# Two-layer differential-attention transformer with pooling branch, dense and expert feed-forward

A Trainium2 kernel in raw Bass, and a series of changes to it. Each change is traced through the code, then its result is given.

The kernel runs two layers over 256 prompt tokens and 8 sample tokens, held transposed in `xT` with 264 columns. Each layer has a modulated norm, differential attention with a paged cache for the samples, a pooling branch and a merge; layer 0 then has a dense feed-forward and layer 1 has eight routed experts. Weights come as pages through an 18-slot ring, with three more slots for the experts, and the tensor engine counts each consumed page in `pages_used`. Each engine runs its own instruction queue over eight shared PSUM banks and one SBUF area that is laid out anew for each phase. All order between queues comes from semaphores whose counts grow over the whole program, and `Step` makes the vector engine wait for its own instruction.

## The inputs

The reference program's inputs, by name, type and shape:

~~~text
x_prompt: float32 [1, 256, 1024]
x_sample: float32 [8, 1, 1024]
c_prompt: float32 [1, 1024]
c_sample: float32 [8, 1024]
cache_k: float32 [2, 20, 128, 4, 2, 64]
cache_v: float32 [2, 20, 128, 4, 128]
state_pool: float32 [2, 8, 15, 512]
page_table: int32 [8, 2]
rel_bias: float32 [32, 4]
w_ada: float32 [2, 1024, 6144]
b_ada: float32 [2, 6144]
g_mix: float32 [2, 1024]
g_ffn: float32 [2, 1024]
w_in: float32 [2, 1024, 4096]
q_norm: float32 [2, 2, 64]
k_norm: float32 [2, 2, 64]
diff_lambda: float32 [2, 4, 64]
subln: float32 [2, 128]
w_pool: float32 [2, 4, 128, 128]
pool_scale: float32 [2, 512]
w_branch: float32 [2, 1024, 1024]
w_out: float32 [2, 1024, 1024]
w_ff_gate: float32 [1, 1024, 2816]
w_ff_up: float32 [1, 1024, 2816]
w_ff_down: float32 [1, 2816, 1024]
w_router: float32 [1, 1024, 8]
w_exp_gate: float32 [1, 8, 1024, 3584]
w_exp_up: float32 [1, 8, 1024, 3584]
w_exp_down: float32 [1, 8, 3584, 1024]
~~~

## The kernel

This version passes the check below. Parts that the changes do not touch are left out, as marked.

~~~python
from collections import namedtuple
from contextlib import ExitStack
import numpy as np
import concourse.bass as bass
from concourse import mybir
F32 = mybir.dt.float32
I32 = mybir.dt.int32
ALU = mybir.AluOpType
ACT = mybir.ActivationFunctionType
AX = mybir.AxisListType
P = 128
LAYERS = 2
D = 1024
DC = D // P
S = 256
NS = 8
T = S + NS
NC = 1 + NS
H = 4
HD = 64
QC = 4
ZC = 16
GC = 16
EPS = 1e-6
WINDOWS = (2, 4, 8, 16)
BUF = 15
PAGE = 128
PAGES = 2
PHYS = 20
PAST = PAGE * PAGES
BUCKETS, MAXDIST = 32, 128
FF = 2816
FE = 3584
E = 8
CAP = 96
BODY = 7
BODIES = FE // P // BODY
FF_GROUPS = (6, 6, 5, 5)
RING = 18
ERING = 3 * BODY
SCALE = HD ** -0.5
LAM_INIT = [0.8 - 0.6 * float(np.exp(-0.3 * l)) for l in range(LAYERS)]
MASKED = -1.0e30
KV_RING = 4
WL = 384
_SIZES = [("ident", 128), ("halves", 128), ("ones", 128), ("before", 128), ("onehot_w", WL), ("onehot_s", PAST + 1),
          ("comb_a", 32), ("comb_b", 32), ("slot", CAP), ("first", 8), ("valid", 3), ("pick", NS * P), ("inv", 64)]
CO = {}
# ... lines 49 to 52 left out
CW = _at
def bucket(n):
    half = BUCKETS // 2
    if n < half:
        return n
    return min(BUCKETS - 1, half + int(np.log(n / half) / np.log(MAXDIST / half) * (BUCKETS - half) + 1e-9))
def constants():
    c = np.zeros((P, CW), np.float32)
    def put(name, a):
        c[:a.shape[0], CO[name][0]:CO[name][0] + a.shape[1]] = a
# ... lines 63 to 81 left out
    put("slot", np.tile(np.arange(CAP), (P, 1)))
    put("first", np.tile(np.arange(8, 0, -1), (P, 1)))
# ... lines 84 to 90 left out
    put("inv", np.tile(i.reshape(1, 64), (P, 1)))
    return c
class Step:
    def __init__(self, engine, sem):
        self.engine, self.sem, self.n = engine, sem, 0
    def __call__(self, instruction):
        self.n += 1
        instruction.then_inc(self.sem, 1)
        self.engine.wait_ge(self.sem, self.n)
def build(nc, A, O, const_in):
    ctx = ExitStack()
    with ctx:
        def sb(name, shape, dt=F32):
            return ctx.enter_context(nc.sbuf_tensor(name, shape, dt))
        def sem(name):
            return ctx.enter_context(nc.semaphore(name))
        bank = [ctx.enter_context(nc.psum_tensor(f"bank{i}", [P, 512], F32)) for i in range(8)]
# ... lines 108 to 124 left out
        zero = sb("zero", [P, 1])
        zeros = sb("zeros", [P, 4 * CAP], mybir.dt.bfloat16)
        root = sb("root", [P, 2, T])
        inv = sb("inv", [P, T])
        w_pool = sb("w_pool", [P, H, P])
        w_route = sb("w_route", [P, DC, E])
        table = sb("table", [1, NS * PAGES], I32)
        AREA = 22250
        area = sb("area", [P, AREA])
        def layout(parts, at=0):
            out = {}
            for name, shape in parts:
                n = int(np.prod(shape[1:]))
                v = area[0:shape[0], at:at + n]
                if len(shape) == 3:
                    v = v.rearrange("p (a b) -> p a b", a=shape[1])
                elif len(shape) == 4:
                    v = v.rearrange("p (a b c) -> p a b c", a=shape[1], b=shape[2])
                out[name] = v
                at += n
            assert at <= AREA, at
            return out
        def const(name, rows=P):
            return cst[0:rows, CO[name][0]:CO[name][1]]
        ident, ones, halves, before = const("ident"), const("ones"), const("halves"), const("before")
        inv_count = const("inv").rearrange("p (g t) -> p g t", g=H)
        PRO = layout([("x_tok", [P, 2, D]), ("xs_tok", [NS, D]), ("c_tok", [NC, D]), ("c_act", [NC, D]),
# ... lines 152 to 155 left out
        ATT = layout([("q_raw", [P, H, T]), ("qz", [P, 2, H, S]), ("q_s", [P, H, NS]), ("kT", [P, H, T]),
# ... lines 157 to 166 left out
        FFN = layout([("extra", [P, 3, D]), ("silu", [P, BODY, T]), ("act", [P, BODY, T]), ("fT", [P, DC, T]),
# ... lines 168 to 171 left out
                      ("count", [P, E]), ("tmp_s", [P, DC, NS])])
        y_out = layout([("y_out", [P, 3, D])])["y_out"]
        count_i = sb("count_i", [P, E], I32)
        extra = FFN["extra"]
        def slot(s):
            if s < RING:
                return ring[:, s, :, :]
            return extra[:, s - RING, :].rearrange("p (c n) -> p c n", c=DC)
        bias_dram = nc.dram_tensor("bias_rows", [P, H * WL], F32, kind="Internal").ap()
        names = """inputs_in tokens_in page_in_cache pages_used silu_c c_mm c_out x_mm x_out vec_mm vec_out wide_ready bias_mm bias_out
                 bias_wrote bias_in lam_exp lam_ready state_mm state_out ada_mm mod_out square_out sum_mm root_out h_ready
                 z_mm z_out gate_out qk_square qk_sum_mm qk_root qk_ready qs_mm ks_ready spread_mm raw_ready
                 v_mm v_out k_mm k_out vs_mm vs_out us_mm us_out score_mm score_out top_ready exp_out a_ready a_mm aT_out
                 av_mm o_out raw_s_mm raw_s_out top_s_ready exp_s_out prob_s_ready a_s_mm a_s_out av_s_mm o_s_out
                 o_square o_sum_mm o_root o_ready d_ready pool_mm y_ready branch_mm branch_out merged out_mm x_new
                 gate_mm up_mm silu_out act_out y_mm y_added n_mm f_zero f_ready h_tok_mm h_tok_out route_mm logits_out
                 sel_ready rank_mm routed got_ready h_got_mm h_got_out put_mm put_out yT_mm yT_out y_tok_mm y_tok_out
                 put_y_mm f_added expert_done cmb_wide_ready cmb_mm cmb_out final_mm final_out stored dve_step act_step
                 kv_used w_pool_in pooled cur_ready got_one act_raw exp_two v_out_u""".split()
        s = namedtuple("Semaphores", names)(*[sem(name) for name in names])
        page_in = [sem(f"page_in_{i}") for i in range(ERING)]
        kv_in = [sem(f"kv_in_{i}") for i in range(KV_RING)]
        block = ctx.enter_context(nc.Block())
        INPUTS = 16 * 11
        LAYER_PAGES = 48 + 32 + 8 + 8
        FF_PAGES = 3 * FF // P
        DENSE_CHUNKS = FF // P
        STRAIGHT = LAYERS * LAYER_PAGES + FF_PAGES
        assert FF_PAGES % RING == FF_PAGES - 3 * RING and (LAYER_PAGES + FF_PAGES) % RING == 0
        landed = [16 * len(range(i, STRAIGHT, RING)) for i in range(RING)] + [0] * 3
        eslot = [(STRAIGHT + i) % RING for i in range(RING)] + [RING, RING + 1, RING + 2]
        def cols(w, j):
            return w[:, j * P:(j + 1) * P].rearrange("(c p) n -> p c n", p=P)
# ... lines 205 to 224 left out
        def layer_page(l):
            return l * (LAYER_PAGES + FF_PAGES)
        def experts(dve, step, f, act_t, silu):
            F = FFN
# ... lines 229 to 240 left out
            def at(j):
                return m[:, :, j:j + 1]
            def choose(j, one):
                step(dve.tensor_reduce(at(j), logit, AX.X, ALU.max))
                step(dve.tensor_tensor(key, logit, at(j).to_broadcast([P, 3, E]), ALU.is_equal))
                step(dve.tensor_tensor(key, key, order, ALU.mult))
                step(dve.tensor_reduce(at(2), key, AX.X, ALU.max))
                step(dve.tensor_tensor(one, key, at(2).to_broadcast([P, 3, E]), ALU.is_equal))
# ... lines 249 to 252 left out
            dve.tensor_copy(at(3), at(2)).then_inc(s.logits_out, 1)
            dve.wait_ge(s.exp_two, 1)
            step(dve.tensor_scalar(at(2), at(3), 1.0, None, ALU.add))
            step(dve.reciprocal(at(0), at(2)))
# ... lines 257 to 270 left out
            with dve.Fori(0, E) as e:
                count = dve.value_load(count_i[0:1, bass.ds(e, 1)], min_val=0, max_val=T)
                cur = F["cur"]
                for i, src in enumerate(("rank", "sel", "wt")):
                    dve.tensor_copy(cur[:, :, i:i + 1], F[src][:, :, bass.ds(e, 1)]).then_inc(s.cur_ready, 1)
                with dve.If(count < CAP + 1):
                    dve.wait_ge(s.cur_ready, e * 3 + 3)
                    for i in range(3):
                        dve.tensor_scalar(F["got"][:, i, :], const("slot"), cur[:, i, 0:1], cur[:, i, 1:2],
                                          ALU.is_equal, ALU.mult).then_inc(s.got_one, 1)
                    dve.wait_ge(s.got_one, e * 3 + 3)
                    dve.tensor_tensor(F["got_w"], F["got"], cur[:, :, 2:3].to_broadcast([P, 3, CAP]), ALU.mult).then_inc(s.got_ready, 1)
                    dve.wait_ge(s.got_ready, e + 1)
                    for half in range(2):
                        dve.wait_ge(s.h_got_mm, e * 2 + half + 1)
                        dve.tensor_copy(F["h_got"][:, 4 * half:4 * half + 4, :],
                                        bank[6 + half][:, 0:4 * CAP].rearrange("p (c n) -> p c n", c=4)).then_inc(s.h_got_out, 1)
                    dve.wait_ge(s.put_mm, e + 1)
                    dve.tensor_copy(F["put"], bank[4][0:CAP, 0:T]).then_inc(s.put_out, 1)
                with dve.Else():
                    dve.wait_ge(s.cur_ready, e * 3 + 3)
                    dve.tensor_copy(F["cmb_wide"], cur[:, :, 2:3].to_broadcast([P, 3, P])).then_inc(s.got_ready, 1)
                    dve.wait_ge(s.got_ready, e + 1)
                    dve.wait_ge(s.act_out, e * (BODIES * BODY) + DENSE_CHUNKS)
                    dve.wait_ge(s.put_mm, e + 1)
                    dve.tensor_copy(F["cmb"], bank[6][:, 0:T]).then_inc(s.put_out, 1)
                    dve.wait_ge(s.put_out, e + 1)
                    dve.sem_inc(s.h_got_out, 2)
                    dve.sem_inc(s.got_one, 3)
                with dve.Fori(0, BODIES) as b:
                    n = e * BODIES + b
                    k = n * BODY + DENSE_CHUNKS
                    adds = n * DC + len(FF_GROUPS) * DC
                    with dve.If(count < CAP + 1):
                        dve.wait_ge(s.pages_used, n * ERING + STRAIGHT)
                        for c in range(BODY):
                            dve.wait_ge(s.silu_out, k + (c + 1))
                            dve.wait_ge(s.pages_used, n * ERING + (STRAIGHT + 2 * c + 2))
                            dve.tensor_tensor(act_t[:, c, 0:CAP], bank[2 + c % 2][:, 0:CAP], silu[:, c, 0:CAP],
                                              ALU.mult).then_inc(s.act_out, 1)
                        dve.sem_inc(s.y_added, DC)
                        dve.sem_inc(s.act_raw, BODY)
                    with dve.Else():
                        dve.wait_ge(s.pages_used, n * ERING + STRAIGHT)
                        for c in range(BODY):
                            dve.wait_ge(s.silu_out, k + (c + 1))
                            dve.wait_ge(s.pages_used, n * ERING + (STRAIGHT + 2 * c + 2))
                            dve.tensor_tensor(act_t[:, c, :], bank[2 + c % 2][:, 0:T], silu[:, c, :], ALU.mult).then_inc(s.act_raw, 1)
                            dve.wait_ge(s.act_raw, n * BODY + (c + 1))
                            dve.tensor_tensor(act_t[:, c, :], act_t[:, c, :], F["cmb"], ALU.mult).then_inc(s.act_out, 1)
                        for j in range(DC):
                            if j < DC - 1:
                                dve.wait_ge(s.y_mm, n * (DC - 1) + (len(FF_GROUPS) * (DC - 1) + j + 1))
                            else:
                                dve.wait_ge(s.pages_used, n * ERING + (STRAIGHT + ERING))
                            dve.wait_ge(s.y_added, adds + j)
                            dve.wait_ge(s.f_added, e * DC + 1)
                            dve.tensor_tensor(f[:, j, :], bank[4 + j % 4][:, 0:T], f[:, j, :], ALU.add).then_inc(s.y_added, 1)
                with dve.If(count < CAP + 1):
                    for half in range(2):
                        dve.wait_ge(s.pages_used, e * (BODIES * ERING) + (STRAIGHT + BODIES * ERING))
                        dve.tensor_copy(F["y"][:, 4 * half:4 * half + 4, :],
                                        bank[4 + half][:, 0:4 * CAP].rearrange("p (c n) -> p c n", c=4)).then_inc(s.yT_out, 1)
# ... lines 334 to 411 left out
                def load(src, i, n):
                    if n >= KV_RING:
                        pool.wait_ge(s.kv_used, n - KV_RING + 1)
                    pool.dma_start(ATT["kv"][:, n % KV_RING, :], src).then_inc(kv_in[n % KV_RING], 16)
# ... lines 416 to 444 left out
        def _(act):
# ... lines 446 to 455 left out
            def norm(n):
                act.wait_ge(s.x_new, DC * n) if n else act.wait_ge(s.x_out, DC)
                act.activation(sq[:, :, :], xT[:, :, :], ACT.Square).then_inc(s.square_out, 1)
                act.wait_ge(s.sum_mm, n + 1)
                if n:
                    act.wait_ge(s.h_ready, DC * n)
                if n % 2:
                    act.wait_ge(s.o_ready, 2 * (n + 1))
                act.activation(root[:, 0, :], bank[1][:, 0:T], ACT.Sqrt, bias=eps[:, 0:1], scale=1.0 / D).then_inc(s.root_out, 1)
            for l in range(LAYERS):
# ... lines 466 to 509 left out
                for h in range(H):
                    if h >= 2:
                        act.wait_ge(s.o_sum_mm, 4 * l + h - 1)
                    act.activation(ATT["o_sq"][:, h % 2, :], oT[:, h, :], ACT.Square).then_inc(s.o_square, 1)
                for h in range(H):
                    act.wait_ge(s.o_sum_mm, 4 * l + h + 1)
                    if h >= 2:
                        act.wait_ge(s.o_ready, 4 * l + h - 1)
                    act.activation(root[:, h % 2, :], bank[4 + h % 2][:, 0:T], ACT.Sqrt, bias=eps[:, 0:1],
                                   scale=1.0 / P).then_inc(s.o_root, 1)
                for g in range(H):
                    act.wait_ge(s.pool_mm, 4 * l + g + 1)
                    act.activation(ATT["yT"][:, g, :], bank[g % 2][:, 0:T], ACT.Identity, bias=zero[:, 0:1],
                                   scale=vecT[:, 128 + 4 * l + g:129 + 4 * l + g]).then_inc(s.y_ready, 1)
                norm(2 * l + 1)
                if l == 0:
                    k, at = 0, LAYER_PAGES
                    for n in FF_GROUPS:
                        for c in range(n):
                            act.wait_ge(s.pages_used, at + 2 * c + 1)
                            if c == 0:
                                act.wait_ge(s.act_out, k) if k else act.wait_ge(s.pooled, 1)
                            act.activation(FFN["silu"][:, c, :], bank[c % 2][:, 0:T], ACT.Silu).then_inc(s.silu_out, 1)
                            k += 1
                        at += 3 * n
                else:
                    act.wait_ge(s.pooled, LAYERS)
                    act.wait_ge(s.logits_out, 1)
                    act.activation(FFN["max"][:, :, 3:4], FFN["max"][:, :, 3:4], ACT.Exp).then_inc(s.exp_two, 1)
                    act.wait_ge(s.routed, 1)
                    with act.Fori(0, E) as e:
                        count = act.value_load(count_i[0:1, bass.ds(e, 1)], min_val=0, max_val=T)
                        with act.Fori(0, BODIES) as b:
                            k = (e * BODIES + b) * BODY
                            with act.If(count < CAP + 1):
                                for c in range(BODY):
                                    act.wait_ge(s.pages_used, (e * BODIES + b) * ERING + (STRAIGHT + 2 * c + 1))
                                    if c == 0:
                                        act.wait_ge(s.act_out, k + DENSE_CHUNKS)
                                    act.activation(FFN["silu"][:, c, 0:CAP], bank[c % 2][:, 0:CAP], ACT.Silu).then_inc(s.silu_out, 1)
                            with act.Else():
                                for c in range(BODY):
                                    act.wait_ge(s.pages_used, (e * BODIES + b) * ERING + (STRAIGHT + 2 * c + 1))
                                    if c == 0:
                                        act.wait_ge(s.act_out, k + DENSE_CHUNKS)
                                    act.activation(FFN["silu"][:, c, :], bank[c % 2][:, 0:T], ACT.Silu).then_inc(s.silu_out, 1)
        @block.tensor
        def _(pe):
            used = [0]
            def page():
                i = used[0] % RING
                pe.wait_ge(page_in[i], 16 * (used[0] // RING + 1))
                used[0] += 1
                return slot(i)
            def column(out, w, x):
                for c in range(DC):
                    mm = pe.matmul(out, w[:, c, :], x[:, c, :], start=(c == 0), stop=(c == DC - 1))
                mm.then_inc(s.pages_used, 1)
            pe.wait_ge(s.inputs_in, INPUTS)
            pe.wait_ge(s.tokens_in, 16 * 6)
            pe.transpose(bank[0][:, 0:112], PRO["vec_a"], ident[0:112, 0:112])
# ... lines 571 to 599 left out
            def modulation(b, n):
                for j in range(n):
                    column(bank[b][:, NC * j:NC * j + NC], page(), cT)
            def sums(n):
                pe.wait_ge(s.square_out, n + 1)
                for c in range(DC):
                    mm = pe.matmul(bank[1][:, 0:T], ones, sq[:, c, :], start=(c == 0), stop=(c == DC - 1))
                mm.then_inc(s.sum_mm, 1)
            for l in range(LAYERS):
# ... lines 609 to 654 left out
                def by_tokens(b, src, i):
                    for h in range(H):
                        t = pe.transpose(bank[b][:, h * P:(h + 1) * P], src[:, h, i * P:(i + 1) * P], ident)
                    return t
# ... lines 659 to 662 left out
                by_tokens(7, ATT["kT"], 1).then_inc(s.k_mm, 1)
                def score(n):
                    h, i = n // 2, n % 2
                    w = P * (i + 1)
                    if n < 4:
                        pe.wait_ge(s.gate_out, GC * l + 12 + n + 1)
                    else:
                        pe.wait_ge(s.score_out, 8 * l + n - 3)
                    for m in range(2):
                        mm = pe.matmul(bank[2 + n % 4][:, m * S:m * S + w], ATT["qz"][:, m, h, i * P:(i + 1) * P],
                                       ATT["kT"][:, h, 0:w], start=True, stop=True)
                    mm.then_inc(s.score_mm, 1)
# ... lines 675 to 680 left out
                pe.wait_ge(s.v_out, 2 * l + 2)
                pe.wait_ge(s.v_out_u, l + 1)
                for g in range(H):
                    t = pe.transpose(bank[1][0:23, g * P:(g + 1) * P], ATT["u_last"][:, g, :], ident)
                t.then_inc(s.us_mm, 1)
                pe.wait_ge(s.k_out, 2 * l + 1)
                for j in range(PAGES):
                    pe.transpose(bank[6][0:64, j * P:(j + 1) * P], ATT["raw_s"][:, j, :], ident)
                pe.matmul(bank[6][0:64, PAST:PAST + 1], ATT["new_d"].rearrange("p a b -> p (a b)"), ones[0:NS, 0:1],
                          start=True, stop=True).then_inc(s.raw_s_mm, 1)
                def turn(h):
                    if h == 0:
                        pe.wait_ge(s.vs_out, l + 1)
                    elif h == 1:
                        pe.wait_ge(s.us_out, l + 1)
                    else:
                        pe.wait_ge(s.aT_out, 4 * l + h - 1)
                    pe.wait_ge(s.a_ready, 8 * l + 2 * h + 2)
                    for at, (i, kb) in enumerate(((0, 0), (1, 0), (1, 1))):
                        t = pe.transpose(bank[h % 2][:, at * P:(at + 1) * P], ATT["a"][:, i, kb * P:(kb + 1) * P], ident)
                    t.then_inc(s.a_mm, 1)
                def output(h):
                    if h == 0:
                        pe.wait_ge(s.raw_s_out, l + 1)
                    else:
                        pe.wait_ge(s.o_out, 4 * l + h)
                    pe.wait_ge(s.aT_out, 4 * l + h + 1)
                    pe.matmul(bank[6][:, 0:S], ATT["v_tok"][:, 0, h * P:(h + 1) * P], ATT["aT"][:, h % 2, 0:S],
                              start=True, stop=False, skip_group_check=True)
                    pe.matmul(bank[6][:, P:S], ATT["v_tok"][:, 1, h * P:(h + 1) * P], ATT["aT"][:, h % 2, S:S + P],
                              start=False, stop=True, skip_group_check=True).then_inc(s.av_mm, 1)
                turn(0)
                pe.wait_ge(s.k_out, 2 * l + 2)
                modulation(7, 32)
                score(4)
                score(5); turn(1); output(0)
                score(6); turn(2); output(1)
                score(7); turn(3); output(2); output(3)
                pe.wait_ge(s.prob_s_ready, l + 1)
                pe.wait_ge(s.score_out, 8 * (l + 1))
                for j in range(PAGES):
                    pe.matmul(bank[2][:, 32 * j:32 * j + 32], ATT["prob_s"][:, j * P:(j + 1) * P], comb_m[:, :],
                              start=True, stop=True)
                pe.matmul(bank[2][:, 64:96], ATT["new_wide"], comb_m[:, :], start=True, stop=True).then_inc(s.a_s_mm, 1)
                pe.wait_ge(s.a_s_out, l + 1)
                for i in range(NS * PAGES):
                    b, j = i // PAGES, i % PAGES
                    n = 2 * NS * PAGES * l + NS * PAGES + i
                    pe.wait_ge(kv_in[n % KV_RING], 16 * (n // KV_RING + 1))
                    for h in range(H):
                        mm = pe.matmul(bank[3][:, 32 * j + h * NS + b:32 * j + h * NS + b + 1],
                                       ATT["kv"][:, n % KV_RING, h * P:(h + 1) * P],
                                       ATT["a_s"][:, 32 * j + h * NS + b:32 * j + h * NS + b + 1],
                                       start=True, stop=True)
                    mm.then_inc(s.kv_used, 1)
                for h in range(H):
                    pe.wait_ge(s.o_square, 4 * l + h + 1)
                    if h >= 2:
                        pe.wait_ge(s.o_root, 4 * l + h - 1)
                    pe.matmul(bank[4 + h % 2][:, 0:T], ones, ATT["o_sq"][:, h % 2, :], start=True, stop=True).then_inc(s.o_sum_mm, 1)
                for g in range(H):
                    if g == 0:
                        pe.wait_ge(s.w_pool_in, 16 * (l + 1))
                        pe.wait_ge(s.d_ready, l + 1)
                        pe.wait_ge(s.aT_out, 4 * (l + 1))
                    if g >= 2:
                        pe.wait_ge(s.y_ready, 4 * l + g - 1)
                    pe.matmul(bank[g % 2][:, 0:T], w_pool[:, g, :], ATT["yT"][:, g, :], start=True, stop=True).then_inc(s.pool_mm, 1)
                pe.wait_ge(s.y_ready, 4 * (l + 1))
                pe.wait_ge(s.o_ready, 4 * (l + 1))
                pe.wait_ge(s.o_s_out, l + 1)
                for j in range(8):
                    if j >= 2:
                        pe.wait_ge(s.branch_out, 8 * l + j - 1)
                    w = page()
                    for half, x in ((0, oT), (1, ATT["yT"])):
                        for c in range(H):
                            mm = pe.matmul(bank[2 + 2 * (j % 2) + half][:, 0:T], w[:, 4 * half + c, :], x[:, c, :],
                                           start=(c == 0), stop=(c == H - 1))
                    mm.then_inc(s.pages_used, 1)
                out_bank = (0, 1, 6)
                pe.wait_ge(s.mod_out, 2 * l + 2)
                for j in range(8):
                    if j >= 3:
                        pe.wait_ge(s.x_new, 2 * DC * l + j - 2)
                    w = page()
                    for c in range(DC):
                        if j == 0:
                            pe.wait_ge(s.branch_out, 8 * l + c + 1)
                        mm = pe.matmul(bank[out_bank[j % 3]][:, 0:T], w[:, c, :], hT[:, c, :], start=(c == 0), stop=(c == DC - 1))
                    mm.then_inc(s.pages_used, 1)
                pe.wait_ge(s.x_new, 2 * DC * l + DC)
                sums(2 * l + 1)
                pe.wait_ge(s.h_ready, 2 * DC * (l + 1))
                def gate_up(c, k, w, x, n):
                    for half, read in ((0, s.silu_out), (1, s.act_out)):
                        if c >= 2 or not isinstance(k, int) or k:
                            pe.wait_ge(read, k + max(c - 1, 0))
                        column(bank[2 * half + c % 2][:, 0:n], w(2 * c + half), x)
# ... lines 780 to 859 left out
                    def w(i):
                        at = eslot[i]
                        pe.wait_ge(page_in[at], n * 16 + (landed[at] + 16))
                        return slot(at)
# ... lines 864 to 904 left out
        def _(dve):
            step = Step(dve, s.dve_step)
            def wide(v, shape):
                return v.to_broadcast(list(shape))
# ... lines 909 to 921 left out
            dve.tensor_reduce(lam[:, :], PRO["lam_prod"], AX.X, ALU.add).then_inc(s.lam_ready, 1)
            dve.wait_ge(s.vec_mm, 1)
            dve.tensor_copy(vecT[:, :], bank[0][:, 0:142]).then_inc(s.vec_out, 1)
            dve.wait_ge(s.vec_out, 1)
            for l in range(LAYERS):
                step(dve.tensor_scalar(sub_gain[:, l:l + 1], vecT[:, 136 + l:137 + l], 1.0 - LAM_INIT[l], None, ALU.mult))
            dve.wait_ge(s.c_mm, 1)
            dve.tensor_copy(cT[:, :, :], bank[1][:, 0:DC * NC].rearrange("p (c n) -> p c n", c=DC)).then_inc(s.c_out, 1)
            for c in range(DC):
                dve.wait_ge(s.x_mm, c + 1)
                dve.tensor_copy(xT[:, c, :], bank[2 + c % 4][:, 0:T]).then_inc(s.x_out, 1)
            for h in range(H):
                dve.wait_ge(s.bias_mm, h + 1)
                dve.tensor_copy(PRO["bias_row"][:, h, :], bank[6 + h % 2][:, 0:WL]).then_inc(s.bias_out, 1)
            dve.wait_ge(s.bias_mm, H + 1)
            dve.tensor_copy(bias_s[:, :], bank[1][0:64, 0:PAST + 1]).then_inc(s.bias_out, 1)
            dve.wait_ge(s.lam_exp, 1)
            for l in range(LAYERS):
# ... lines 940 to 946 left out
                    if g < H - 1:
                        step(r)
                    else:
                        r.then_inc(s.state_out, 1)
            dve.wait_ge(s.state_out, LAYERS)
            def norm(l, which):
                n = 2 * l + which
                sh, sc = mod[:, 24 * which:24 * which + 8, :], mod[:, 24 * which + 8:24 * which + 16, :]
                g = vecT[:, (96, 112)[which] + 8 * l:(96, 112)[which] + 8 * l + 8]
                if n:
                    dve.wait_ge(s.h_ready, DC * n)
                if which:
                    dve.wait_ge(s.o_ready, H * (l + 1))
                step(dve.scalar_tensor_tensor(out=gain[:, :, :], in0=sc, scalar=1.0,
                                              in1=g.unsqueeze(2).broadcast_to([P, DC, NC]), op0=ALU.add, op1=ALU.mult))
                dve.wait_ge(s.root_out, n + 1)
                step(dve.reciprocal(inv[:, :], root[:, 0, :]))
                step(dve.tensor_tensor(hT[:, :, :], xT[:, :, :], inv[:, :].unsqueeze(1).broadcast_to([P, DC, T]), ALU.mult))
                step(dve.tensor_tensor(hT[:, :, S:T], hT[:, :, S:T], gain[:, :, 1:NC], ALU.mult))
                step(dve.tensor_tensor(hT[:, :, S:T], hT[:, :, S:T], sh[:, :, 1:NC], ALU.add))
                for c in range(DC):
                    dve.tensor_scalar(hT[:, c, 0:S], hT[:, c, 0:S], gain[:, c, 0:1], sh[:, c, 0:1],
                                      ALU.mult, ALU.add).then_inc(s.h_ready, 1)
            for l in range(LAYERS):
                L = layer_page(l)
                if l:
                    dve.wait_ge(s.x_new, 2 * DC * l)
                dve.wait_ge(s.pages_used, L + 16)
                dve.tensor_tensor(mod[:, 0:16, :], bank[0][:, 0:16 * NC].rearrange("p (c n) -> p c n", c=16),
                                  vecT[:, 48 * l:48 * l + 16].unsqueeze(2).broadcast_to([P, 16, NC]),
                                  ALU.add).then_inc(s.mod_out, 1)
                dve.wait_ge(s.mod_out, 2 * l + 1)
                norm(l, 0)
                step(dve.scalar_tensor_tensor(out=comb_m[:, :], in0=const("comb_b", 64), scalar=neglam[0:64, l:l + 1],
                                              in1=const("comb_a", 64), op0=ALU.mult, op1=ALU.add))
                if l:
                    dve.wait_ge(s.pooled, 1)
                else:
                    dve.wait_ge(s.bias_wrote, 16)
                    dve.wait_ge(s.bias_mm, H + 1)
                step(dve.memset(ATT["qz"][HD:P, 0, :, :], 0.0))
                step(dve.memset(ATT["qz"][0:HD, 1, :, :], 0.0))
                step(dve.memset(ATT["u_ext"][:, :, 0:BUF], 0.0))
                def read_z(i):
                    dve.wait_ge(s.pages_used, L + 16 + i + 1)
                    z, b = i % QC, bank[2 + i % 4]
                    if i < 12:
                        dst = (ATT["q_raw"], ATT["kT"], ATT["vT"])[i // QC]
                        dve.tensor_copy(dst[:, z, :], b[:, 0:T]).then_inc(s.z_out, 1)
                    else:
                        step(dve.tensor_copy(ATT["u_ext"][:, z, BUF:BUF + S], b[:, 0:S]))
                        dve.tensor_copy(ATT["u_s"][:, z, :], b[:, S:T]).then_inc(s.z_out, 1)
                def norm_qk(i):
                    dve.wait_ge(s.qk_root, 8 * l + i + 1)
                    dve.wait_ge(s.qk_ready, 8 * l + i) if i else dve.wait_ge(s.h_ready, DC * (2 * l + 1))
                    step(dve.reciprocal(inv[:, :], root[:, i % 2, :]))
                    g = vecT[:, (138, 140)[i // QC] + l:(138, 140)[i // QC] + l + 1]
# ... lines 1004 to 1049 left out
                def pooling():
# ... lines 1051 to 1057 left out
                    for g, w in enumerate(WINDOWS):
# ... lines 1059 to 1067 left out
                        else:
                            r.then_inc(s.d_ready, 1)
                def scores(n):
                    h, i = n // 2, n % 2
                    w = P * (i + 1)
                    prob = ATT["prob"][:, 2 * (n % 2):2 * (n % 2) + 2, 0:w]
                    top = ATT["top"][:, 2 * (n % 2):2 * (n % 2) + 2]
                    dve.wait_ge(s.score_mm, 8 * l + n + 1)
                    if n >= 2:
                        dve.wait_ge(s.a_ready, 8 * l + n - 1)
                    dve.scalar_tensor_tensor(out=prob, in0=bank[2 + n % 4][:, :].rearrange("p (m k) -> p m k", m=2)[:, :, 0:w],
                                             scalar=SCALE, in1=bias[:, h, S - w:S].unsqueeze(1).broadcast_to([P, 2, w]),
                                             op0=ALU.mult, op1=ALU.add).then_inc(s.score_out, 1)
                    dve.wait_ge(s.score_out, 8 * l + n + 1)
                    step(dve.tensor_reduce(top, prob, AX.X, ALU.max))
                    dve.tensor_scalar(top, top, -1.0, None, ALU.mult).then_inc(s.top_ready, 1)
                def weights(n):
                    w = P * (n % 2 + 1)
                    prob = ATT["prob"][:, 2 * (n % 2):2 * (n % 2) + 2, 0:w]
                    total, rec = ATT["sum"][:, 2 * (n % 2):2 * (n % 2) + 2], ATT["rec"][:, 2 * (n % 2):2 * (n % 2) + 2]
                    dve.wait_ge(s.exp_out, 2 * (8 * l + n + 1))
                    step(dve.reciprocal(rec, total))
                    step(dve.tensor_tensor(rec[:, 1:2], rec[:, 1:2], neglam[:, l:l + 1], ALU.mult))
                    step(dve.tensor_scalar(prob[:, 0, :], prob[:, 0, :], rec[:, 0:1], None, ALU.mult))
                    if n >= 2:
                        dve.wait_ge(s.a_mm, 4 * l + n // 2)
                    dve.scalar_tensor_tensor(out=ATT["a"][:, n % 2, 0:w], in0=prob[:, 1, :], scalar=rec[:, 1:2],
                                             in1=prob[:, 0, :], op0=ALU.mult, op1=ALU.add).then_inc(s.a_ready, 1)
                def read_o(h):
                    dve.wait_ge(s.av_mm, 4 * l + h + 1)
                    dve.tensor_copy(oT[:, h, 0:S], bank[6][:, 0:S]).then_inc(s.o_out, 1)
                scores(0); scores(1); weights(0); scores(2); weights(1); scores(3)
                dve.wait_ge(s.vs_mm, l + 1)
                dve.tensor_copy(ATT["vs_tok"], bank[0][0:NS, :]).then_inc(s.vs_out, 1)
                dve.wait_ge(s.us_mm, l + 1)
                dve.tensor_copy(ATT["u_tok"], bank[1][0:23, :]).then_inc(s.us_out, 1)
                prob_s, top_s = ATT["prob_s"], ATT["top_s"]
                dve.wait_ge(s.raw_s_mm, l + 1)
                dve.scalar_tensor_tensor(out=prob_s, in0=bank[6][0:64, 0:PAST + 1], scalar=SCALE, in1=bias_s[:, :],
                                         op0=ALU.mult, op1=ALU.add).then_inc(s.raw_s_out, 1)
                dve.wait_ge(s.raw_s_out, l + 1)
                step(dve.tensor_reduce(top_s[:, 0:1], prob_s, AX.X, ALU.max))
                dve.tensor_scalar(top_s[:, 1:2], top_s[:, 0:1], -1.0, None, ALU.mult).then_inc(s.top_s_ready, 1)
                weights(2); scores(4); weights(3)
                dve.wait_ge(s.exp_s_out, l + 1)
                step(dve.reciprocal(top_s[:, 3:4], top_s[:, 2:3]))
                step(dve.tensor_scalar(prob_s, prob_s, top_s[:, 3:4], None, ALU.mult))
                dve.tensor_copy(ATT["new_wide"], prob_s[:, PAST:PAST + 1].to_broadcast([64, P])).then_inc(s.prob_s_ready, 1)
                scores(5); weights(4); scores(6); weights(5); read_o(0)
                scores(7); weights(6); read_o(1); weights(7); read_o(2); read_o(3)
                dve.wait_ge(s.a_s_mm, l + 1)
                dve.tensor_copy(ATT["a_s"], bank[2][:, 0:96]).then_inc(s.a_s_out, 1)
                dve.wait_ge(s.pages_used, L + 80)
                dve.tensor_tensor(mod[:, 16:48, :], bank[7][:, 0:32 * NC].rearrange("p (c n) -> p c n", c=32),
                                  vecT[:, 48 * l + 16:48 * l + 48].unsqueeze(2).broadcast_to([P, 32, NC]),
                                  ALU.add).then_inc(s.mod_out, 1)
                pooling()
                dve.wait_ge(s.kv_used, 2 * NS * PAGES * (l + 1))
                dve.wait_ge(s.a_s_out, l + 1)
                tmp = ATT["tmp_s"][:, 0:H, :]
# ... lines 1128 to 1138 left out
                for h in range(H):
                    dve.wait_ge(s.o_root, 4 * l + h + 1)
                    dve.wait_ge(s.o_ready, H * l + h) if h else dve.wait_ge(s.qk_ready, 8 * (l + 1))
                    step(dve.reciprocal(inv[:, :], root[:, h % 2, :]))
                    dve.scalar_tensor_tensor(out=oT[:, h, :], in0=oT[:, h, :], scalar=sub_gain[:, l:l + 1], in1=inv[:, :],
                                             op0=ALU.mult, op1=ALU.mult).then_inc(s.o_ready, 1)
                for j in range(8):
                    dve.wait_ge(s.pages_used, L + 80 + j + 1)
                    dve.wait_ge(s.gate_out, GC * (l + 1))
                    b = 2 + 2 * (j % 2)
# ... lines 1149 to 1197 left out
_INS = ["x_prompt", "x_sample", "c_prompt", "c_sample", "cache_k", "cache_v", "state_pool", "page_table", "rel_bias",
        "w_ada", "b_ada", "g_mix", "g_ffn", "w_in", "q_norm", "k_norm", "diff_lambda", "subln", "w_pool", "pool_scale",
        "w_branch", "w_out", "w_ff_gate", "w_ff_up", "w_ff_down", "w_router", "w_exp_gate", "w_exp_up", "w_exp_down"]
_OUTS = [((1, 256, 1024), "float32"), ((8, 1, 1024), "float32"), ((2, 1, 256, 4, 2, 64), "float32"),
         ((2, 1, 256, 4, 128), "float32"), ((2, 1, 15, 512), "float32"), ((2, 8, 1, 4, 2, 64), "float32"),
         ((2, 8, 1, 4, 128), "float32"), ((2, 8, 15, 512), "float32")]
def kernel(**inputs):
# ... lines 1205 to 1208 left out
    for name in _INS + ["constants"]:
        a = constants() if name == "constants" else np.ascontiguousarray(inputs[name])
        arrays[f"in_{name}"] = a
        given[name] = nc.dram_tensor(f"in_{name}", a.shape, mybir.dt.from_np(a.dtype), kind="ExternalInput").ap()
    outs = [nc.dram_tensor(f"out_{i}", shape, mybir.dt.from_np(np.dtype(dtype)), kind="ExternalOutput").ap()
# ... lines 1214 to 1218 left out
~~~

## The check

Each version is built for the chip and then run in the instruction-level simulator with its race detector on. The run must end, and the outputs must be finite and agree with the reference within bounds. A version can fail by a data race (a PSUM bank conflict among them), a semaphore race, a deadlock, NaN or inf, wrong values, a read of memory that it has not written, or a refusal by the build. The simulator fills memory that was never written with NaN and refuses most reads of bytes that still belong to an earlier tile.

## Change 1, to the kernel above

~~~diff
--- before.py
+++ after.py
@@ -1,4 +1,3 @@
-from collections import namedtuple
 from contextlib import ExitStack
 import numpy as np
 import concourse.bass as bass
@@ -131,6 +130,7 @@
         table = sb("table", [1, NS * PAGES], I32)
         AREA = 22250
         area = sb("area", [P, AREA])
+        print("left", nc.sbuf_bytes_remaining)
         def layout(parts, at=0):
             out = {}
             for name, shape in parts:
@@ -178,7 +178,8 @@
                 return ring[:, s, :, :]
             return extra[:, s - RING, :].rearrange("p (c n) -> p c n", c=DC)
         bias_dram = nc.dram_tensor("bias_rows", [P, H * WL], F32, kind="Internal").ap()
-        names = """inputs_in tokens_in page_in_cache pages_used silu_c c_mm c_out x_mm x_out vec_mm vec_out wide_ready bias_mm bias_out
+        S_ = {}
+        for name in """inputs_in tokens_in page_in_cache pages_used silu_c c_mm c_out x_mm x_out vec_mm vec_out wide_ready bias_mm bias_out
                  bias_wrote bias_in lam_exp lam_ready state_mm state_out ada_mm mod_out square_out sum_mm root_out h_ready
                  z_mm z_out gate_out qk_square qk_sum_mm qk_root qk_ready qs_mm ks_ready spread_mm raw_ready
                  v_mm v_out k_mm k_out vs_mm vs_out us_mm us_out score_mm score_out top_ready exp_out a_ready a_mm aT_out
@@ -187,10 +188,14 @@
                  gate_mm up_mm silu_out act_out y_mm y_added n_mm f_zero f_ready h_tok_mm h_tok_out route_mm logits_out
                  sel_ready rank_mm routed got_ready h_got_mm h_got_out put_mm put_out yT_mm yT_out y_tok_mm y_tok_out
                  put_y_mm f_added expert_done cmb_wide_ready cmb_mm cmb_out final_mm final_out stored dve_step act_step
-                 kv_used w_pool_in pooled cur_ready got_one act_raw exp_two v_out_u""".split()
-        s = namedtuple("Semaphores", names)(*[sem(name) for name in names])
+                 kv_used w_pool_in pooled cur_ready got_one act_raw exp_two v_out_u""".split():
+            S_[name] = sem(name)
         page_in = [sem(f"page_in_{i}") for i in range(ERING)]
         kv_in = [sem(f"kv_in_{i}") for i in range(KV_RING)]
+        class Names:
+            pass
+        s = Names()
+        s.__dict__.update(S_)
         block = ctx.enter_context(nc.Block())
         INPUTS = 16 * 11
         LAYER_PAGES = 48 + 32 + 8 + 8
@@ -529,7 +534,7 @@
                             act.wait_ge(s.pages_used, at + 2 * c + 1)
                             if c == 0:
                                 act.wait_ge(s.act_out, k) if k else act.wait_ge(s.pooled, 1)
-                            act.activation(FFN["silu"][:, c, :], bank[c % 2][:, 0:T], ACT.Silu).then_inc(s.silu_out, 1)
+                            act.activation(FFN["silu"][:, c, :], bank[k % 2][:, 0:T], ACT.Silu).then_inc(s.silu_out, 1)
                             k += 1
                         at += 3 * n
                 else:
@@ -733,11 +738,6 @@
                                        ATT["a_s"][:, 32 * j + h * NS + b:32 * j + h * NS + b + 1],
                                        start=True, stop=True)
                     mm.then_inc(s.kv_used, 1)
-                for h in range(H):
-                    pe.wait_ge(s.o_square, 4 * l + h + 1)
-                    if h >= 2:
-                        pe.wait_ge(s.o_root, 4 * l + h - 1)
-                    pe.matmul(bank[4 + h % 2][:, 0:T], ones, ATT["o_sq"][:, h % 2, :], start=True, stop=True).then_inc(s.o_sum_mm, 1)
                 for g in range(H):
                     if g == 0:
                         pe.wait_ge(s.w_pool_in, 16 * (l + 1))
@@ -746,6 +746,11 @@
                     if g >= 2:
                         pe.wait_ge(s.y_ready, 4 * l + g - 1)
                     pe.matmul(bank[g % 2][:, 0:T], w_pool[:, g, :], ATT["yT"][:, g, :], start=True, stop=True).then_inc(s.pool_mm, 1)
+                for h in range(H):
+                    pe.wait_ge(s.o_square, 4 * l + h + 1)
+                    if h >= 2:
+                        pe.wait_ge(s.o_root, 4 * l + h - 1)
+                    pe.matmul(bank[4 + h % 2][:, 0:T], ones, ATT["o_sq"][:, h % 2, :], start=True, stop=True).then_inc(s.o_sum_mm, 1)
                 pe.wait_ge(s.y_ready, 4 * (l + 1))
                 pe.wait_ge(s.o_ready, 4 * (l + 1))
                 pe.wait_ge(s.o_s_out, l + 1)
~~~

The change prints the remaining SBUF bytes, holds the semaphores in a plain class, indexes the dense Silu input by `k % 2` instead of `c % 2`, and moves the `o_sum_mm` loop behind the `pool_mm` loop. Two things are to be checked: whether `bank[k % 2]` is the bank that `gate_up` filled for that chunk, and whether `y_ready` can reach the `pool_mm` loop's waits before `o_sum_mm` is incremented.

`gate_up` writes a gate product to `bank[2 * half + c % 2]` with `half` 0, so to `bank[c % 2]`. The activation now reads `bank[k % 2]`, and `k` runs on over `FF_GROUPS = (6, 6, 5, 5)`. The groups start at k = 0, 6, 12 and 17. In the first three, k and c have equal parity. In the fourth, c = 0 meets k = 17, so Silu reads `bank[1]` while the gate product is in `bank[0]`. This is a fault, but it lies in the dense feed-forward, behind all of layer 0's attention.

In layer 0 the `pool_mm` loop issues g = 0 and 1. At g = 2 the tensor engine waits for `y_ready` >= 4 * 0 + 2 - 1 = 1. Only the `ATT["yT"]` activation adds to `y_ready`, and the `o_square` loop stands earlier on that scalar queue. That loop squares h = 0 and 1, then at h = 2 waits for `o_sum_mm` >= 1.

The matmuls that add to `o_sum_mm` now stand behind the `pool_mm` loop. The tensor engine waits with `y_ready` at 0, the scalar engine waits with `o_sum_mm` at 0, and neither queue can advance. This circle closes before any dense chunk.

Verdict: it deadlocks.

Result: the version deadlocked.

~~~text
DeadlockException: Deadlock detected!
simulate(): machine quiescent with 26 timeline(s) still parked — deadlock:
  Core 0: PE waits for ACT, ACT waits for PE.
  The program has branches, so an instruction said to be still to come may never run.
  Core 0: PE is stuck at I-2761 (Matmult, kernel.py:748): y_ready (Sem169) is 0 and must be >= 1. ACT I-1374 (Activation, kernel.py:527) would add 1, but c
~~~

## Change 2, to the kernel above

This one passes the check and is taken as given; a later change starts from it.

~~~diff
--- before.py
+++ after.py
@@ -1,4 +1,3 @@
-from collections import namedtuple
 from contextlib import ExitStack
 import numpy as np
 import concourse.bass as bass
@@ -131,6 +130,7 @@
         table = sb("table", [1, NS * PAGES], I32)
         AREA = 22250
         area = sb("area", [P, AREA])
+        print("left", nc.sbuf_bytes_remaining)
         def layout(parts, at=0):
             out = {}
             for name, shape in parts:
@@ -178,7 +178,8 @@
                 return ring[:, s, :, :]
             return extra[:, s - RING, :].rearrange("p (c n) -> p c n", c=DC)
         bias_dram = nc.dram_tensor("bias_rows", [P, H * WL], F32, kind="Internal").ap()
-        names = """inputs_in tokens_in page_in_cache pages_used silu_c c_mm c_out x_mm x_out vec_mm vec_out wide_ready bias_mm bias_out
+        S_ = {}
+        for name in """inputs_in tokens_in page_in_cache pages_used silu_c c_mm c_out x_mm x_out vec_mm vec_out wide_ready bias_mm bias_out
                  bias_wrote bias_in lam_exp lam_ready state_mm state_out ada_mm mod_out square_out sum_mm root_out h_ready
                  z_mm z_out gate_out qk_square qk_sum_mm qk_root qk_ready qs_mm ks_ready spread_mm raw_ready
                  v_mm v_out k_mm k_out vs_mm vs_out us_mm us_out score_mm score_out top_ready exp_out a_ready a_mm aT_out
@@ -187,10 +188,14 @@
                  gate_mm up_mm silu_out act_out y_mm y_added n_mm f_zero f_ready h_tok_mm h_tok_out route_mm logits_out
                  sel_ready rank_mm routed got_ready h_got_mm h_got_out put_mm put_out yT_mm yT_out y_tok_mm y_tok_out
                  put_y_mm f_added expert_done cmb_wide_ready cmb_mm cmb_out final_mm final_out stored dve_step act_step
-                 kv_used w_pool_in pooled cur_ready got_one act_raw exp_two v_out_u""".split()
-        s = namedtuple("Semaphores", names)(*[sem(name) for name in names])
+                 kv_used w_pool_in pooled cur_ready got_one act_raw exp_two v_out_u""".split():
+            S_[name] = sem(name)
         page_in = [sem(f"page_in_{i}") for i in range(ERING)]
         kv_in = [sem(f"kv_in_{i}") for i in range(KV_RING)]
+        class Names:
+            pass
+        s = Names()
+        s.__dict__.update(S_)
         block = ctx.enter_context(nc.Block())
         INPUTS = 16 * 11
         LAYER_PAGES = 48 + 32 + 8 + 8
~~~

## Change 3, on top of change 2

~~~diff
--- before.py
+++ after.py
@@ -1101,7 +1101,7 @@
                 def read_o(h):
                     dve.wait_ge(s.av_mm, 4 * l + h + 1)
                     dve.tensor_copy(oT[:, h, 0:S], bank[6][:, 0:S]).then_inc(s.o_out, 1)
-                scores(0); scores(1); weights(0); scores(2); weights(1); scores(3)
+                scores(0); scores(1); weights(0); scores(2); weights(1); scores(3); weights(2)
                 dve.wait_ge(s.vs_mm, l + 1)
                 dve.tensor_copy(ATT["vs_tok"], bank[0][0:NS, :]).then_inc(s.vs_out, 1)
                 dve.wait_ge(s.us_mm, l + 1)
@@ -1113,7 +1113,7 @@
                 dve.wait_ge(s.raw_s_out, l + 1)
                 step(dve.tensor_reduce(top_s[:, 0:1], prob_s, AX.X, ALU.max))
                 dve.tensor_scalar(top_s[:, 1:2], top_s[:, 0:1], -1.0, None, ALU.mult).then_inc(s.top_s_ready, 1)
-                weights(2); scores(4); weights(3)
+                scores(4); weights(3)
                 dve.wait_ge(s.exp_s_out, l + 1)
                 step(dve.reciprocal(top_s[:, 3:4], top_s[:, 2:3]))
                 step(dve.tensor_scalar(prob_s, prob_s, top_s[:, 3:4], None, ALU.mult))
~~~

The change moves `weights(2)` ahead of the copies into `vs_tok` and `u_tok` and of the `prob_s` score work, directly behind `scores(3)`. Two things are to be checked: whether `exp_out` can reach the value that `weights(2)` awaits before `top_s_ready` is incremented, and whether `a_mm` can reach `4 * l + 1` before `vs_out` reaches `l + 1`.

`weights(2)` awaits `exp_out` >= 2 * (8 * l + 2 + 1), which is 6 in layer 0. Ahead of it `scores(0)` to `scores(3)` have raised `top_ready` four times. The scalar lines that add to `exp_out` are not printed. They need not be settled, because even with `exp_out` at 6 the same call has a second wait.

Since n is 2, `weights(2)` also waits for `a_mm` >= 4 * l + n // 2, which is 1 in layer 0, before it overwrites `ATT["a"][:, 0, 0:w]`. `a_mm` rises only in `turn(h)`, whose transposes read `ATT["a"]`, and the first increment belongs to `turn(0)`. For h = 0 that function begins with `pe.wait_ge(s.vs_out, l + 1)`, which is 1, because its transposes go to `bank[0]`, where the values for `vs_tok` lie.

`vs_out` is raised only by the copy into `ATT["vs_tok"]`. In the version it starts from, that copy preceded `weights(2)`; now it stands behind it on the vector queue. In layer 0 the vector engine waits with `a_mm` at 0, the tensor engine waits in `turn(0)` with `vs_out` at 0, and the copy that would release it is never issued.

Verdict: it deadlocks.

Result: the version deadlocked.

~~~text
DeadlockException: Deadlock detected!
simulate(): machine quiescent with 13 timeline(s) still parked — deadlock:
  Core 0: DVE waits for PE, PE waits for DVE.
  The program has branches, so an instruction said to be still to come may never run.
  Core 0: DVE is stuck at I-5913 (TensorScalarPtr, kernel.py:1099): a_mm (Sem150) is 0 and must be >= 1. PE I-2336 (Matmult, kernel.py:705) would add 1, but comes 3 instructions after I-2333, where PE is stuck; 7 more instructions would add to it.
  Core 0: PE is stuck at I-2333 (EventSemaphore, just before kernel.py:705): vs_out (Sem142) is 0 and must be >= 1. DVE I-5915 (TensorCopy, kernel.py:1106) would add 1, but comes 1 instruction after I-5913, where DVE is stuck; 1 more instr
~~~

## Change 4, to the kernel above

~~~diff
--- before.py
+++ after.py
@@ -953,10 +953,6 @@
                 n = 2 * l + which
                 sh, sc = mod[:, 24 * which:24 * which + 8, :], mod[:, 24 * which + 8:24 * which + 16, :]
                 g = vecT[:, (96, 112)[which] + 8 * l:(96, 112)[which] + 8 * l + 8]
-                if n:
-                    dve.wait_ge(s.h_ready, DC * n)
-                if which:
-                    dve.wait_ge(s.o_ready, H * (l + 1))
                 step(dve.scalar_tensor_tensor(out=gain[:, :, :], in0=sc, scalar=1.0,
                                               in1=g.unsqueeze(2).broadcast_to([P, DC, NC]), op0=ALU.add, op1=ALU.mult))
                 dve.wait_ge(s.root_out, n + 1)
@@ -969,8 +965,6 @@
                                       ALU.mult, ALU.add).then_inc(s.h_ready, 1)
             for l in range(LAYERS):
                 L = layer_page(l)
-                if l:
-                    dve.wait_ge(s.x_new, 2 * DC * l)
                 dve.wait_ge(s.pages_used, L + 16)
                 dve.tensor_tensor(mod[:, 0:16, :], bank[0][:, 0:16 * NC].rearrange("p (c n) -> p c n", c=16),
                                   vecT[:, 48 * l:48 * l + 16].unsqueeze(2).broadcast_to([P, 16, NC]),
~~~

The change removes the vector engine's waits on `h_ready` and `o_ready` at the head of `norm`, and its wait on `x_new` at the start of each later layer. Two things are to be checked: whether all earlier reads of `gain` have finished when `norm` overwrites it, and whether `root_out` can reach `n + 1` only after the `xT` updates and the earlier reads of `inv` have finished.

The readers of `gain` in `norm` are vector instructions: one stepped multiply and eight `tensor_scalar` that raise `h_ready` to DC * (n + 1). For n = 2 the vector queue first waits for `pages_used` >= L + 16 = 162 + 16 = 178. Layer 0 has 96 pages before the feed-forward, and behind them the tensor queue waits for `h_ready` >= 16, so all reads by n = 1 precede, and with them the reads by n = 0 of `mod[:, 0:16, :]`, which is overwritten next. For n = 1 and 3 the readers belong to `norm(l, 0)`. The vector queue is a strict FIFO, as the Trainium skill's PSUM page states. The `comb_m` instruction follows them there and `Step` awaits its completion; `norm_qk` also waits for `h_ready` >= 8 or 24 at i = 0. The reads are over before the overwrite.

The scalar engine's `norm(n)` raises `root_out`. It first awaits `x_new` and `h_ready` at DC * n, and for odd n `o_ready` at 2 * (n + 1), so 4 and 8. These equal the removed counts. `dve.wait_ge(s.root_out, n + 1)` still stands before `inv` is written and `xT` is read. The `inv` readers that raise `o_ready` are thereby covered, and the multiply in `norm` is stepped.

Verdict: it passes the check.

Result: the version passed the check.

## Change 5, to the kernel above

~~~diff
--- before.py
+++ after.py
@@ -709,10 +709,7 @@
                               start=True, stop=False, skip_group_check=True)
                     pe.matmul(bank[6][:, P:S], ATT["v_tok"][:, 1, h * P:(h + 1) * P], ATT["aT"][:, h % 2, S:S + P],
                               start=False, stop=True, skip_group_check=True).then_inc(s.av_mm, 1)
-                turn(0)
-                pe.wait_ge(s.k_out, 2 * l + 2)
-                modulation(7, 32)
-                score(4)
+                score(4); turn(0)
                 score(5); turn(1); output(0)
                 score(6); turn(2); output(1)
                 score(7); turn(3); output(2); output(3)
~~~

The change issues `score(4)` ahead of `turn(0)` on the tensor engine and takes out the wait on `k_out` and the call `modulation(7, 32)` that stood between them. Two things are to be checked: whether `score(4)` finds `bank[2]` already read when it runs before `turn(0)`, and whether the `page()` calls still match the loaded pages and the `pages_used` counts awaited elsewhere.

`score(4)` has h = 2 and i = 0 and writes `bank[2 + n % 4]`, which is `bank[2]`. It waits for `score_out` >= 8 * l + 4 - 3, so 1 in layer 0. The vector engine's `scores(0)` raises that count with the instruction that reads `bank[2]`, and the one wait in that call before the instruction is for `score_mm` >= 1. The bank has therefore been read, and nothing in `turn(0)` is needed first.

`LAYER_PAGES = 48 + 32 + 8 + 8` counts a layer's pages, and 32 of the 48 are those of `modulation(7, 32)`. Without the call, `pages_used` stands at 48 when the outputs are done. The vector engine, behind `read_o(3)` and the copy into `a_s`, still waits for `pages_used` >= L + 80, which is 80 in layer 0.

The tensor engine's next `page()` is in the branch loop. Before it stand waits on `o_square`, then on `d_ready` >= 1 and `o_ready` >= 4. `pooling()` raises `d_ready` and the loop after it raises `o_ready`, both on the vector queue behind the wait for 80. The circle closes at 48. The branch loop would also take pages meant for the modulation, but it is never reached.

Verdict: it deadlocks.

Result: the version deadlocked.

~~~text
DeadlockException: Deadlock detected!
simulate(): machine quiescent with 25 timeline(s) still parked — deadlock:
  core 0 I-1074: parked on SemWait { wait: SyncWait { sync_type: semaphore, id: 168, ant_name: Some("pool_mm"), wait_mode: sem_ge_imm, wait_value: Some(4), wait_reg: None }, receive_overhead_ns: 8 }
  core 0 I-1356: parked on SemWait { wait: SyncWait { sync_type: semaphore, id: 162, ant_name: Some("o_s_out"), wait_mode: sem_ge_imm, wait_value: Some(1), wait_reg: None }, receive_overhead_ns: 4 }
  core 0 I-167: parked on SemWait { wait: SyncWait { sync_type: semaphore, id: 103, ant_name: Some("pages_used"), wait_mode: sem_ge_imm, wait_value: Some(49), wait_reg: None }, receive_overhead_ns: 0 }
[cut]
~~~
